# A change to a kernel

A Trainium2 kernel in raw Bass. Each change is traced through the code before it is run; then its result is given, and at the end why.

## The inputs

From the reference program:

~~~python
D_MODEL = 1024
BATCH = 1
SEQ = 256
DEPTH = 1
CONV_DIM = 512
CONV_WIDTH = 31
GLA_HEADS = 4
GLA_DK = 128
GLA_DV = 256
GLA_LOWRANK = 16
GLA_TAU = 16.0
GLA_CHUNK = 64
QK_DIM = GLA_HEADS * GLA_DK
V_DIM = GLA_HEADS * GLA_DV
N_BRANCH = 2
N_GROUPS = 4
EXPERTS_PER_GROUP = 8
N_EXPERTS = N_GROUPS * EXPERTS_PER_GROUP
TOP_K = 2
D_EXPERT = 512
EPS = 1e-6
N_MOD = 6
IN_SIZES = (2 * CONV_DIM, QK_DIM, QK_DIM, V_DIM, V_DIM, GLA_LOWRANK, N_BRANCH * D_MODEL)
IN_DIM = 2 * CONV_DIM + 2 * QK_DIM + 2 * V_DIM + GLA_LOWRANK + N_BRANCH * D_MODEL
DEPTH_2 = 2
D_MIX = D_MODEL
HEAD_DIM = 64
RWKV_WIDTH = D_MIX // 2
RWKV_HEADS = RWKV_WIDTH // HEAD_DIM
MOBA_WIDTH = D_MIX - RWKV_WIDTH
MOBA_HEADS = MOBA_WIDTH // HEAD_DIM
DECAY_LORA = 64
ICLR_LORA = 64
GATE_LORA = 128
RWKV_PROJ = 3 * RWKV_WIDTH + DECAY_LORA + ICLR_LORA + GATE_LORA
MOBA_PROJ = 3 * MOBA_WIDTH
D_PROJ = RWKV_PROJ + MOBA_PROJ
LNX_EPS = 64e-5
MOBA_BLOCK = 256
MOBA_TOPK = 3
MOBA_Q_CHUNK = 16
MEM_LEN = 256
def setup_inputs(seed=0):
    out = dict(first_inputs(seed))
    for name, value in second_inputs(seed + 1).items():
        if name != "x":
            out[name + "_2"] = value
    return out
def setup_inputs(seed=0):
    import zlib
    import numpy as np
    out = dict(_drawn_inputs(seed))
    spreads = {}
    factors = {'g_norm1': 3.083,
     'b_dw': 6.805,
     'g_conv_ln': 5.958,
     'b_conv_ln': 8.0,
     'b_conv_pw': 8.0,
     'b_a2': 8.0,
     'g_gla_norm': 5.902,
     'b_router_g': 8.0,
     'b_router_e': 8.0,
     'final_norm_g_2': 2.861,
     'ffn1_norm_g_2': 4.603,
     'mix_norm_g_2': 3.033,
     'rwkv_a0_2': 3.18,
     'rwkv_k_k_2': 4.798,
     'rwkv_k_a_2': 3.936,
     'rwkv_ln_g_2': 5.639,
     'rwkv_ln_b_2': 6.058,
     'xattn_norm_g_2': 8.0,
     'mem_norm_g_2': 8.0,
     'ffn2_norm_g_2': 5.871}
    for name, (base, spread) in spreads.items():
        noise = np.random.default_rng([zlib.crc32(name.encode()), seed]).standard_normal(out[name].shape)
        drawn = base * np.exp(spread * noise) if base else spread * noise
        out[name] = jnp.asarray(drawn.astype(out[name].dtype))
    for name, factor in factors.items():
        out[name] = (out[name] * factor).astype(out[name].dtype)
    return out
~~~

## The kernel

This version passes the check below. Parts that the changes do not touch are left out, as marked.

~~~python
import concourse.bass as bass
from concourse import mybir
from contextlib import ExitStack
import numpy as np
F32 = mybir.dt.float32
ALU = mybir.AluOpType
ACT = mybir.ActivationFunctionType
AX = mybir.AxisListType
P = 128
SEQ = 256
D = 1024
KD = D // P
NT = SEQ // P
# ... lines 14 to 17 left out
CONV_DIM, CONV_WIDTH = 512, 31
GH, GDK, GDV, LOWRANK, TAU = 4, 128, 256, 16, 16.0
NG, EPG, NE, DE = 4, 8, 32, 512
DEPTH_2 = 2
W = 512
HD = 64
NH = 8
RB = 32
# ... lines 26 to 29 left out
BIG = 1.0e30
VECTOR_STEPS = 87
# ... lines 32 to 44 stand in the diff
    c[:, EYE] = i == j
    for n in range(7):
# ... lines 47 to 53 stand in the diff
    c[:, ONES] = 1.0
    c[:, DESC] = P - j
    c[:, LOWER] = i > j
    return c
BUCKET_START = list(range(17)) + [21, 27, 35, 46, 59, 77, 99, 128, 166, 216]
NDIST = 3 * P
def bucket_onehot():
    out = np.zeros((RB, NDIST), np.float32)
# ... lines 62 to 90 left out
J1 = {key: j for j, key in enumerate(PIECES1)}
J_MOE = len(PIECES1)
N36 = NG + NE
COL_A1 = 2 * CONV_DIM + 2 * GH * GDK + 2 * GH * GDV
# ... lines 95 to 100 stand in the diff
UP_MOE, DOWN_MOE = 4 * PAIRS, 2 * PAIRS
def build(nc, a, out):
    ctx = ExitStack()
    with ctx:
        def sem(name):
            return ctx.enter_context(nc.semaphore(name))
        def sb(name, shape, where=None):
            return (where or ctx).enter_context(nc.sbuf_tensor(name, [P] + shape, F32))
        bank = [ctx.enter_context(nc.psum_tensor(f"bank{n}", [P, 512], F32)) for n in range(8)]
        x = sb("x", [NT, D])
        xT = sb("xT", [KD, SEQ])
        xs = sb("xs", [NT, D])
        ring = sb("ring", [SLOTS, SLOT])
        K = sb("K", [NCONST, P])
        neghalf = sb("neghalf", [8])
        ss = sb("ss", [8])
        ms = sb("ms", [8])
        rstd = sb("rstd", [8])
        eye = K[:, EYE, :]
# ... lines 120 to 125 left out
        x_ready = sem("x_ready")
        ss_ready = sem("ss_ready")
        ms_ready = sem("ms_ready")
        rstd_ready = sem("rstd_ready")
        xs_act = sem("xs_act")
        xs_dve = sem("xs_dve")
        tr_full = sem("tr_full")
        xT_act = sem("xT_act")
        xT_dve = sem("xT_dve")
# ... lines 135 to 139 left out
        def flat(t):
            return t.rearrange("p a b -> p (a b)")
        def slot_w(s, k, n):
            return ring[:, s, 0:k * n].rearrange("p (k n) -> p k n", k=k)
        class Steps:
# ... lines 145 to 149 left out
            def sync(self, back=0):
                self.eng.wait_ge(self.s, self.base + self.n - back)
            def loop(self, count, per, start=0):
                outer = self.base + self.n
                with self.eng.Fori(0, count) as i:
                    self.base, self.n = outer + i * per, 0
                    yield i
# ... lines 157 to 163 stand in the diff
            return row.rearrange("p (q k) -> p k q", k=KD) if before_moe(n) else row
        def norm_sums(act, n, src=None, ready=None):
            src = x if src is None else src
            for t in range(NT):
                if t == 1 and ready is not None:
                    act.wait_ge(x_ready, ready)
                last = nc.scalar.activation(xs[:, t, :], src[:, t, :], ACT.Square, accum_out=ss[:, t:t + 1])
            last.then_inc(ss_ready, 1)
            act.wait_ge(rstd_ready, n + 1)
            nc.scalar.activation(strided(xs[:, 0, :], n), by_chunk(src[:, 0, :], n), ACT.Copy,
                                 scale=rstd[:, 0:1]).then_inc(xs_act, 1)
        def norm_rstd(pool, n):
            pool.wait_ge(ss_ready, n + 1)
            pool.sem_inc(pool_passed, 1)
            nc.gpsimd.tensor_scalar(ms[:, 0:NT], ss[:, 0:NT], 1.0 / D, EPS, ALU.mult, ALU.add).then_inc(ms_ready, 1)
            pool.wait_ge(ms_ready, n + 1)
            nc.gpsimd.tensor_tensor(rstd[:, 0:NT], ms[:, 0:NT], neghalf[:, 0:NT], ALU.pow).then_inc(rstd_ready, 1)
        def norm_scale(dve, n, src=None):
            src = x if src is None else src
            dve.wait_ge(rstd_ready, n + 1)
            nc.vector.tensor_scalar(strided(xs[:, 1, :], n), by_chunk(src[:, 1, :], n), rstd[:, 1:2], None,
                                    ALU.mult).then_inc(xs_dve, 1)
        def transposes(pe, q, src):
            for b in range(KD // 2):
                for k in (2 * b, 2 * b + 1):
                    for t in range(NT):
                        last = nc.tensor.transpose(bank[b][:, (k % 2) * SEQ + t * P:(k % 2) * SEQ + (t + 1) * P],
# ... lines 191 to 198 stand in the diff
        def xT_by_act(act, q, scale, bias=None, dst=None):
            dst = xT if dst is None else dst
            for k in (0, 1, 4, 5):
                act.wait_ge(tr_full, 4 * q + k // 2 + 1)
                if bias is None:
                    last = nc.scalar.activation(dst[:, k, :], tr_bank(k), ACT.Copy, scale=scale[:, k:k + 1])
                else:
                    last = nc.scalar.activation(dst[:, k, :], tr_bank(k), ACT.Identity, scale=scale[:, k:k + 1],
                                                bias=bias[:, k:k + 1])
            last.then_inc(xT_act, 1)
        def xT_by_dve(dve, q, scale, bias=None, dst=None):
            dst = xT if dst is None else dst
            for k in (2, 3, 6, 7):
                dve.wait_ge(tr_full, 4 * q + k // 2 + 1)
                if bias is None:
                    last = nc.vector.tensor_scalar(dst[:, k, :], tr_bank(k), scale[:, k:k + 1], None, ALU.mult)
                else:
                    last = nc.vector.tensor_scalar(dst[:, k, :], tr_bank(k), scale[:, k:k + 1], bias[:, k:k + 1],
                                                   ALU.mult, ALU.add)
# ... lines 218 to 229 stand in the diff
        wa1 = sb("wa1", [KD, LOWRANK], mix)
        wa2 = sb("wa2", [512], mix)
        zpad = sb("zpad", [4, CONV_WIDTH - 1 + SEQ], mix)
        cz = sb("cz", [4, SEQ], mix)
        v = sb("v", [NT, D], mix)
        srT = sb("srT", [KD, SEQ], mix)
        AT = sb("AT", [3, GH * P], mix)
        tmp = sb("tmp", [2, 512], mix)
# ... lines 238 to 243 left out
        KS = sb("KS", [2, GH, SEQ], more_at)
        more_at.close()
# ... lines 246 to 251 stand in the diff
        rt = sb("rt", [NT, 128], moe)
        comb = sb("comb", [NT, NE + 2], moe)
        y = sb("y", [NT, D], moe)
        gf_row = sb("gf_row", [D], moe)
# ... lines 256 to 274 left out
        ada_taken = sem("ada_taken")
# ... lines 276 to 299 left out
        ogT_ready = sem("ogT_ready")
# ... lines 301 to 330 left out
        scattered = sem("scattered")
# ... lines 332 to 337 left out
        def taken(pe, g):
            if g in BY_DVE:
                pe.wait_ge(proj_dve, BY_DVE.index(g) + 1)
            else:
# ... lines 342 to 362 stand in the diff
        lw = sb("lw", [4, SEQ], mix2)
        cw = sb("cw", [4, SEQ], mix2)
# ... lines 365 to 372 left out
        moba = ExitStack()
        qm = sb("qm", [4, SEQ], moba)
        km = sb("km", [4, SEQ], moba)
        vm = sb("vm", [NT, W], moba)
        sm = sb("sm", [2, 384], moba)
        pmT = sb("pmT", [2, 384], moba)
# ... lines 379 to 384 stand in the diff
        Mrk = sb("Mrk", [3, 512], mats)
        Luk = sb("Luk", [3, 512], mats)
# ... lines 387 to 407 left out
        bias_dram = nc.dram_tensor("bias_by_distance", (NH, P, NDIST), F32)
        up_full = {s: sem(f"up_full{s}") for s in (1, 3)}
        mem_loaded = sem("mem_loaded")
        x_first = sem("x_first")
        ffn_out = sem("ffn_out")
        lc_loaded = sem("lc_loaded")
        bd_psum = sem("bd_psum")
        bd_ready = sem("bd_ready")
        bd_stored = sem("bd_stored")
# ... lines 417 to 492 left out
        def sync1(sp):
# ... lines 494 to 520 left out
            for j, key in enumerate(PIECES1):
# ... lines 522 to 527 left out
                if j == 3:
# ... lines 529 to 538 left out
                    sp.dma_start(ga2_row, a["b_ada"][0][5 * D:6 * D].partition_broadcast(P)).then_inc(rows_loaded, 16)
# ... lines 540 to 563 left out
        def pool1(pool):
            nc.gpsimd.memset(ones256[:, :], 1.0).then_inc(filled, 1)
            nc.gpsimd.memset(neghalf[:, :], -0.5).then_inc(filled, 1)
            nc.gpsimd.memset(zpad[:, :, 0:CONV_WIDTH - 1], 0.0).then_inc(filled, 1)
# ... lines 568 to 570 left out
            norm_rstd(pool, 0)
            pool.wait_ge(o_sq, 1)
# ... lines 573 to 579 stand in the diff
                pe.wait_ge(ada_acc, i + 1)
                if i:
                    pe.wait_ge(ada_taken, i)
                if i < 4:
                    for c in range(4):
                        last = nc.tensor.matmul(bank[5][:, c:c + 1], acc[:, i % 2, c * P:(c + 1) * P], ones[:, 0:1],
# ... lines 586 to 598 left out
            pe.wait_ge(xT_act, 1)
            pe.wait_ge(xT_dve, 1)
# ... lines 601 to 698 left out
            pe.wait_ge(ogT_ready, 1)
# ... lines 700 to 709 left out
            for half in range(2):
                s = wait_piece(pe, J1["out", half])
                w = slot_w(s, KD, 512)
                for t in range(NT):
                    for k in range(KD):
                        last = nc.tensor.matmul(bank[2 * half + t][:, :], sgT[:, k, t * P:(t + 1) * P], w[:, k, :],
                                                start=(k == 0), stop=(k == KD - 1))
# ... lines 717 to 722 stand in the diff
            norm_sums(act, 0)
            act.wait_ge(consts_loaded, 32)
            nc.scalar.activation(c_act[:, :], column(cols, C1, "c"), ACT.Silu).then_inc(c_ready, 1)
            act.wait_ge(mod_ready, 1)
            xT_by_act(act, 0, mcol[:, 1, :], mcol[:, 0, :])
# ... lines 728 to 730 left out
            for p in range(2):
                b = full(G_GT + p)
                nc.scalar.activation(flat(cz[:, 2 * p:2 * p + 2, :]), b[:, :], ACT.Sigmoid).then_inc(proj_act, 1)
            for p in range(2):
                b = full(G_Q + p)
                nc.scalar.activation(flat(qT[:, 2 * p:2 * p + 2, :]), b[:, :], ACT.Copy,
                                     scale=GDK ** -0.5).then_inc(proj_act, 1)
            b = full(G_A1)
            nc.scalar.activation(a1T[0:LOWRANK, :], b[0:LOWRANK, 0:SEQ], ACT.Copy).then_inc(proj_act, 1)
# ... lines 740 to 747 left out
            for g in range(G_V, G_R):
                b = full(g)
                half = (g - G_V) // 2
                nc.scalar.activation(v[:, (g - G_V) % 2, half * 512:(half + 1) * 512], b[:, :],
                                     ACT.Copy).then_inc(proj_act, 1)
            for g in range(G_R, G_GATES):
                b = full(g)
                m = 2 * (g - G_R)
                nc.scalar.activation(flat(srT[:, m:m + 2, :]), b[:, :], ACT.Silu).then_inc(proj_act, 1)
                if g == G_R + 1:
                    act.wait_ge(ln_var, 1)
                    nc.scalar.activation(tmp[:, 1, 0:SEQ], tmp[:, 0, 0:SEQ], ACT.Sqrt).then_inc(ln_rstd, 1)
                if g == G_R + 2:
                    act.wait_ge(ln_norm, 1)
                    for k in range(4):
                        last = nc.scalar.activation(cz[:, k, :], cz[:, k, :], ACT.Silu,
                                                    scale=column(cols, C1, "g_conv_ln")[:, k:k + 1],
                                                    bias=column(cols, C1, "b_conv_ln")[:, k:k + 1])
                    last.then_inc(zc_ready, 1)
            for g in range(G_GATES, G_N):
                b = full(g)
                m = 2 * (g - G_GATES)
                nc.scalar.activation(flat(sgT[:, m:m + 2, :]), b[:, :], ACT.Sigmoid).then_inc(proj_act, 1)
                l = g - G_GATES + 1
                act.wait_ge(dist_ready, l)
                nc.scalar.activation(flat(dec[:, :, :]), flat(dec[:, :, :]), ACT.Exp,
                                     scale=1.0 / TAU).then_inc(dec_ready, 1)
            for g in range(4):
                act.wait_ge(o_psum, g + 1)
                for c in range(2):
                    last = nc.scalar.activation(xs[:, g // 2, (2 * (g % 2) + c) * GDV:(2 * (g % 2) + c + 1) * GDV],
                                                bank[4 + g][:, c * GDV:(c + 1) * GDV], ACT.Square,
                                                accum_out=ss[:, 2 * g + c:2 * g + c + 1])
            last.then_inc(o_sq, 1)
            act.wait_ge(o_rstd, 1)
            for h in range(GH):
                last = nc.scalar.activation(xs[:, 0, h * GDV:(h + 1) * GDV],
# ... lines 785 to 794 stand in the diff
            def ada_sum(i):
                s = wait_piece(dve, J1["ada", i])
# ... lines 797 to 799 left out
                st(nc.vector.tensor_scalar(acc[:, i % 2, :], w[:, 0, :], c_act[:, 0:1], None, ALU.mult))
# ... lines 801 to 810 left out
            def ada_take(i):
                dve.wait_ge(ada_psum, i + 1)
                if i < 4:
                    nc.vector.tensor_copy(mcol[:, i // 2, (i % 2) * 4:(i % 2) * 4 + 4],
                                          bank[5][:, 0:4]).then_inc(ada_taken, 1)
                elif 6 <= i < 10:
                    hs = slice((i % 2) * 64, (i % 2) * 64 + 64)
                    nc.vector.tensor_copy(mcol[hs, (i - 2) // 2, :], bank[5][hs, 0:KD]).then_inc(ada_taken, 1)
                else:
# ... lines 820 to 822 left out
                    nc.vector.tensor_tensor(r, bank[5][:, :], r, ALU.add).then_inc(ada_taken, 1)
# ... lines 824 to 981 left out
            for k in range(KD):
                dve.wait_ge(tr_full, 4 + k // 2 + 1)
# ... lines 984 to 986 left out
            last.then_inc(ogT_ready, 1)
# ... lines 988 to 991 left out
            for g in range(4):
# ... lines 993 to 995 left out
                st(nc.vector.tensor_tensor(tmp[:, g % 2, :], bank[g][:, :], ga1_row[:, cs], ALU.mult))
                st.sync()
                ins = nc.vector.tensor_tensor(x[:, t, cs], x[:, t, cs], tmp[:, g % 2, :], ALU.add)
# ... lines 999 to 1018 stand in the diff
            nc.tensor.matmul(bank[5][:, NE:2 * NE], ones, sel[:, 0, :], start=False, stop=True)
# ... lines 1020 to 1025 stand in the diff
                tensor_gathered(pe)
            with pe.Else():
                tensor_dense(pe)
        def tensor_gathered(pe):
# ... lines 1030 to 1053 left out
            def turn(n):
# ... lines 1055 to 1060 left out
                for t in range(NT):
                    last = nc.tensor.transpose(bank[3][:, t * P:(t + 1) * P], whot[:, t, :], eye)
                last.then_inc(whotT_psum, 1)
            def scatter(par, stop=False):
                for t in range(NT):
# ... lines 1066 to 1071 stand in the diff
                pe.wait_ge(xg_act, n + 2)
                pe.wait_ge(xg_dve, n + 2)
# ... lines 1074 to 1098 left out
            pe.wait_ge(whotT_ready, PAIRS + 1)
            pe.wait_ge(ye_act, PAIRS + 1)
            pe.wait_ge(ye_dve, PAIRS + 1)
# ... lines 1102 to 1142 left out
        def scalar_moe(act):
            act.wait_ge(x_ready, 1)
# ... lines 1145 to 1153 left out
            with act.Else():
                with act.Fori(0, PAIRS) as n:
# ... lines 1156 to 1163 stand in the diff
                for k in range(4):
                    last = nc.scalar.activation(xg[:, k, :], bank[0][:, k * P:(k + 1) * P], ACT.Identity,
                                                scale=mcol[:, 3, k:k + 1], bias=mcol[:, 2, k:k + 1])
                last.then_inc(xg_act, 1)
            act.wait_ge(moe_taken, 1)
            nc.scalar.activation(ye[:, 0, :], y[:, 0, 0:512], ACT.Copy).then_inc(ye_act, 1)
            nc.scalar.activation(whotT[:, 1, :], y[:, 0, 0:NT * P], ACT.Copy).then_inc(whotT_ready, 1)
            gathered(0)
            with act.Fori(0, PAIRS // 2) as i:
                for q in range(2):
# ... lines 1174 to 1178 left out
                    nc.scalar.activation(hTg[:, :], bank[2][:, :], ACT.Copy).then_inc(hT_ready, 1)
                    act.wait_ge(whotT_psum, n + 1)
                    nc.scalar.activation(whotT[:, q, :], bank[3][:, 0:NT * P], ACT.Copy).then_inc(whotT_ready, 1)
                    act.wait_ge(hid_down, n * 2 + 2)
                    nc.scalar.activation(ye[:, 0, :], bank[0][:, :], ACT.Copy).then_inc(ye_act, 1)
        def vector_moe(dve, st):
# ... lines 1185 to 1191 stand in the diff
            st.sync()
            def first_max(values, width, top, hot, weight):
                st(nc.vector.tensor_reduce(top, values, AX.X, ALU.max))
                st.sync()
                st(nc.vector.tensor_tensor(hot, values, top.to_broadcast([P, NT, width]), ALU.is_equal))
                st.sync()
                st(nc.vector.tensor_tensor(hot, hot, K[:, DESC, 0:width].unsqueeze(1).to_broadcast([P, NT, width]),
# ... lines 1199 to 1207 left out
            top1, top2, gap, tot = rt[:, :, 48:49], rt[:, :, 49:50], rt[:, :, 64:65], rt[:, :, 65:66]
# ... lines 1209 to 1211 left out
            nc.vector.tensor_tensor(gexp, lgr, gtop.to_broadcast([P, NT, NG]), ALU.subtract).then_inc(gap_ready, 1)
# ... lines 1213 to 1257 left out
            few = dve.value_load(fits[0:1, 0:1], min_val=0, max_val=1)
            with dve.If(few > 0):
# ... lines 1260 to 1283 stand in the diff
                for t in range(NT):
                    last = nc.vector.tensor_tensor(
                        hot[:, t, :].rearrange("p (e c) -> p e c", e=2),
                        K[:, DESC, 0:CAP].unsqueeze(1).to_broadcast([P, 2, CAP]),
                        place[:, t, bass.ds(n * 2, 2)].unsqueeze(2).to_broadcast([P, 2, CAP]), ALU.is_equal)
# ... lines 1289 to 1312 left out
            for i in st.loop(PAIRS // 2, 4):
                for q in range(2):
# ... lines 1315 to 1320 left out
                    gathered(n + 1)
                    dve.wait_ge(whotT_psum, n + 1)
# ... lines 1323 to 1334 stand in the diff
                    dve.wait_ge(moe_silu, n * 4 + g + 1)
                    nc.vector.tensor_tensor(hT[:, g, :], sg[:, g % 2, :], bank[2 * (g % 2) + 1][:, :],
# ... lines 1337 to 1354 left out
                for g in range(4):
                    hidden(g)
# ... lines 1357 to 1365 stand in the diff
        assert PER_LAYER % SLOTS == 0
        def slot_of(j):
# ... lines 1368 to 1387 left out
        def sync2(sp):
# ... lines 1389 to 1399 left out
            def ffn(l, n):
# ... lines 1401 to 1459 left out
            with sp.Fori(0, DEPTH_2) as l:
# ... lines 1461 to 1467 left out
                for j, (w, c, width) in zip(js, mid, strict=True):
                    read(l, j - SLOTS)
# ... lines 1470 to 1490 stand in the diff
                norm_rstd(pool, l * 4 + 4)
                pool.wait_ge(lc_loaded, (l + 1) * 64)
                pool.wait_ge(xT_act, l * 4 + 4)
                pool.wait_ge(xT_dve, l * 4 + 4)
                pool.sem_inc(pool_passed, 1)
                nc.gpsimd.tensor_tensor(gm[:, :, :], memT[:, :, :],
                                        column(lc, C2, "mem_g").unsqueeze(2).to_broadcast([P, KD, SEQ]),
# ... lines 1498 to 1501 left out
                pool.dma_start(k_dram.ap(), flat(k_out[:, :, :])).then_inc(k_stored, 16)
                pool.wait_ge(kv_act, l * 8 + 8)
                pool.sem_inc(pool_passed, 1)
                pool.dma_start(v_dram.ap(), flat(v_out[:, :, :])).then_inc(v_stored, 16)
# ... lines 1506 to 1509 left out
                pool.dma_start(flat(kx[:, :, :]), k_dram.ap()).then_inc(kv_loaded, 16)
                pool.dma_start(flat(vx[:, :, :]), v_dram.ap()).then_inc(kv_loaded, 16)
# ... lines 1512 to 1518 stand in the diff
                pool.dma_start(lora[0:64, :], a["rwkv_w_up_2"][nxt]).then_inc(lc_loaded, 16)
                pool.dma_start(lora[64:P, :], a["rwkv_a_up_2"][nxt]).then_inc(lc_loaded, 16)
                pool.dma_start(gup[:, :], a["rwkv_g_up_2"][nxt]).then_inc(lc_loaded, 16)
            pool.dma_start(gf2_row[:, :], a["final_norm_g_2"].partition_broadcast(P)).then_inc(mem_loaded, 16)
# ... lines 1523 to 1533 stand in the diff
                pe.wait_ge(xT_act, l * 4 + (4 + 3 * n))
                pe.wait_ge(xT_dve, l * 4 + (4 + 3 * n))
                def up(g, par, i=None):
                    turn = 0 if i is None else i
# ... lines 1538 to 1804 left out
            def cross_attention(l):
# ... lines 1806 to 1837 left out
                def values(h):
                    pe.wait_ge(at_tc, l * N_AT + (NH + h + 1))
# ... lines 1840 to 1855 left out
            with pe.Fori(0, DEPTH_2) as l:
# ... lines 1857 to 1859 left out
                pe.wait_ge(xT_act, l * 4 + 5)
                pe.wait_ge(xT_dve, l * 4 + 5)
# ... lines 1862 to 1868 left out
                group_norm(l)
                cross_attention(l)
# ... lines 1871 to 1888 stand in the diff
                xT_by_act(act, l * 4 + 4 + 3 * n, gain)
                def silu(par, count):
                    act.wait_ge(hid_up, count)
                    nc.scalar.activation(fs[:, par, :], bank[2 * par][:, :], ACT.Silu).then_inc(hid_silu, 1)
                silu(0, f * FB + UP_MOE + 1)
                with act.Fori(0, FB // 2) as i:
# ... lines 1895 to 1901 stand in the diff
                    act.wait_ge(proj_full, l * MP + (G_N + m + 1))
                    b = bank[m % 8][:, :]
                    if m < 7:
                        nc.scalar.activation(flat(pT[:, 2 * m:2 * m + 2, :]), b, ACT.Copy).then_inc(proj_act, 1)
                    elif m < 11:
                        t, n = (qm, m - 7) if m < 9 else (km, m - 9)
                        nc.scalar.activation(flat(t[:, 2 * n:2 * n + 2, :]), b, ACT.Copy,
                                             scale=HD ** -0.5 if m < 9 else 1.0).then_inc(proj_act, 1)
                    else:
                        nc.scalar.activation(vm[:, m - 11, :], b, ACT.Copy).then_inc(proj_act, 1)
# ... lines 1912 to 1914 left out
                for k in range(4):
                    st(nc.scalar.activation(kk[:, k, :], pT[:, 4 + k, :], ACT.Copy,
                                            scale=column(lc, C2, "k_k")[:, k:k + 1]))
                st.sync()
                nc.scalar.activation(flat(cw[:, :, :]), flat(kk[:, :, :]), ACT.Square).then_inc(kk_sq, 1)
# ... lines 1920 to 1951 left out
                def expo(h):
# ... lines 1953 to 1956 left out
                    nc.scalar.activation(sm[:, h % 2, P:384], sm[:, h % 2, P:384], ACT.Exp,
                                         bias=small[:, 9 + o:10 + o],
                                         accum_out=small[:, 17 + o:18 + o]).then_inc(at_e, 1)
# ... lines 1960 to 1982 left out
                for hb in range(2):
                    r = l * 2 + hb
                    for idx, (_, _, _, _, by, n) in enumerate(MATS):
                        if by == "act":
                            act.wait_ge(mat_full, r * len(MATS) + (idx + 1))
                            dst = (Noff[:, :], Luk[:, 2, :], Mrb[:, 2, :], Mrk[:, 2, :])[n]
                            nc.scalar.activation(dst, bank[idx % 8][:, :], ACT.Copy).then_inc(mat_act, 1)
                    for n in range(4):
                        act.wait_ge(u_psum, r * 4 + (n + 1))
                        if n % 2 == 0:
                            nc.scalar.activation(Pm[:, n // 2, 0:256], bank[6][:, 0:256], ACT.Copy,
                                                 scale=-1.0).then_inc(u_taken, 1)
                        else:
                            nc.scalar.activation(U[:, n // 2, hb * 256:(hb + 1) * 256], bank[7][:, 0:256],
                                                 ACT.Copy).then_inc(u_taken, 1)
# ... lines 1998 to 2002 left out
                for n in range(2):
                    act.wait_ge(gn_xc, l * 2 + (n + 1))
                    nc.scalar.activation(xs[:, 0, n * 512:(n + 1) * 512], flat(xT[:, 2 * n:2 * n + 2, :]),
                                         ACT.Square).then_inc(gn_sq, 1)
                for n in range(2):
                    act.wait_ge(gn_var, l * 2 + (n + 1))
                    t = xs[:, 1, n * 512:(n + 1) * 512]
                    nc.scalar.activation(t, t, ACT.Sqrt).then_inc(gn_rs, 1)
                for k in range(4):
                    act.wait_ge(gn_norm, l * 2 + (k // 2 + 1))
                    last = nc.scalar.activation(xT[:, k, :], xT[:, k, :], ACT.Identity,
                                                scale=column(lc, C2, "ln_g")[:, k:k + 1],
                                                bias=column(lc, C2, "ln_b")[:, k:k + 1])
# ... lines 2016 to 2022 stand in the diff
                    act.wait_ge(xq_psum, l * 4 + (g + 1))
                    nc.scalar.activation(flat(qx[:, 2 * g:2 * g + 2, :]), bank[g][:, :], ACT.Copy).then_inc(xq_act, 1)
                def expo(h):
                    act.wait_ge(at_max, l * N_AT + (NH + h + 1))
                    if h >= 2:
                        act.wait_ge(at_t, l * N_AT + (NH + h - 1))
                    for t in range(NT):
                        ts = slice(t * SEQ, (t + 1) * SEQ)
                        o = 4 * (h % 2) + t
                        last = nc.scalar.activation(sx[:, h % 2, ts], bank[4 + h % 2][:, ts], ACT.Exp,
                                                    bias=xsm[:, o:o + 1], scale=XHD ** -0.5,
                                                    accum_out=xsm[:, o + 2:o + 3])
                    last.then_inc(at_e, 1)
                def out(h):
                    act.wait_ge(at_o, l * N_AT + (NH + h + 1))
                    nc.scalar.activation(flat(xT[:, 2 * h:2 * h + 2, :]), bank[h][:, :], ACT.Copy).then_inc(xa_oc, 1)
                expo(0)
                for h in range(XH):
                    if h + 1 < XH:
                        expo(h + 1)
                    act.wait_ge(at_t, l * N_AT + (NH + h + 1))
                    if h >= 2:
                        act.wait_ge(at_o, l * N_AT + (NH + h - 1))
                    nc.scalar.activation(pxT[:, h % 2, :], bank[6 + h % 2][:, :], ACT.Copy).then_inc(at_tc, 1)
# ... lines 2047 to 2049 left out
            for l in st.loop(DEPTH_2, 4):
                ffn(l, 0)
# ... lines 2052 to 2069 stand in the diff
                if n == 0:
                    dve.wait_ge(lc_loaded, (l + 1) * 64)
                norm_scale(dve, e)
                xT_by_dve(dve, e, column(lc, C2, ("ffn1_g", "ffn2_g")[n]))
# ... lines 2074 to 2081 left out
                for t in range(NT):
# ... lines 2083 to 2090 left out
                    if t == 0:
                        last.then_inc(x_first, 1)
                last.then_inc(x_ready, 1)
                dve.wait_ge(x_ready, e)
            def add_tokens(b0, done, count, e):
                for g in range(4):
                    half, t = g // 2, g % 2
                    cs = slice(half * 512, (half + 1) * 512)
                    dve.wait_ge(done, count + (g + 1))
                    last = nc.vector.tensor_tensor(x[:, t, cs], x[:, t, cs], bank[b0 + g][:, :], ALU.add)
                    if g == 2:
                        last.then_inc(x_first, 1)
                last.then_inc(x_ready, 1)
                dve.wait_ge(x_ready, e)
            def mixer(l):
# ... lines 2106 to 2267 left out
                nc.vector.tensor_tensor(xT[:, 0:4, :], xT[:, 0:4, :], gT[:, :, :], ALU.mult).then_inc(ycat, 1)
                add_tokens(4, out_psum, l * 8 + 4, l * 4 + 5)
            def cross(l):
                norm_scale(dve, l * 4 + 6)
                xT_by_dve(dve, l * 4 + 6, column(lc, C2, "xattn_g"))
                def maxima(h):
                    dve.wait_ge(at_s, l * N_AT + (NH + h + 1))
# ... lines 2275 to 2281 left out
                def probs(h):
                    dve.wait_ge(at_e, l * N_AT + (NH + h + 1))
# ... lines 2284 to 2296 left out
            for l in st.loop(DEPTH_2, VECTOR_STEPS):
                ffn(l, 0)
                mixer(l)
                cross(l)
                ffn(l, 1)
            norm_scale(dve, 12)
            dve.wait_ge(xs_act, 13)
            dve.wait_ge(xs_dve, 13)
            dve.wait_ge(mem_loaded, 64)
            for t in range(NT):
                last = nc.vector.tensor_tensor(x[:, t, :], xs[:, t, :], gf2_row[:, :], ALU.mult)
            last.then_inc(x_ready, 1)
        block = ctx.enter_context(nc.Block())
        @block.sync
        def _(sp):
            sync1(sp)
            sync2(sp)
            sp.wait_ge(x_ready, 12)
# ... lines 2315 to 2359 left out
    arrays["cols2"] = np.concatenate([tiles(i[second[n]].reshape(DEPTH_2, -1)) for n in C2], axis=2)
# ... lines 2361 to 2370 left out
~~~

## The check

Each version is built for the chip and then run in the instruction-level simulator with its race detector on. The run must end, and the outputs must be finite and agree with the reference within bounds. A version can fail by a data race, a semaphore race, a deadlock, NaN or inf, wrong values, a read of memory that it has not written, or a refusal by the build. The simulator fills memory that was never written with NaN and refuses most reads of bytes that still belong to an earlier tile.

## Change 1, to the kernel above

~~~diff
--- before.py
+++ after.py
@@ -32,13 +32,13 @@
 EYE = 0
 LEV = 1
 LEVT = 8
-UPPER = 15
-UPPER_EQ = 16
-HEADS = 17
-ONES = 18
-DESC = 19
-LOWER = 20
-NCONST = 21
+UPPER = 9
+UPPER_EQ = 10
+HEADS = 11
+ONES = 12
+DESC = 13
+LOWER = 14
+NCONST = 15
 def const_tiles():
     i, j = np.arange(P)[:, None], np.arange(P)[None, :]
     c = np.zeros((P, NCONST, P), np.float32)
@@ -47,7 +47,8 @@
         s = 1 << n
         lev = (i // (2 * s) == j // (2 * s)) & (i % (2 * s) < s) & (j % (2 * s) >= s)
         c[:, LEV + n] = lev
-        c[:, LEVT + n] = lev.T
+        if n == 0:
+            c[:, LEVT] = lev.T
     c[:, UPPER] = i < j
     c[:, UPPER_EQ] = i <= j
     c[:, HEADS] = i // HD == j // HD
@@ -95,6 +96,7 @@
 COL_GATES = COL_A1 + LOWRANK
 PROJ_COLS = [512 * n for n in range(8)] + [COL_GATES + 512 * n for n in range(4)]
 U_BLOCK2 = [sum(1 for j in range(J_MOE) if j % SLOTS == s) for s in range(SLOTS)]
+N_MEM, N_ROUTER, N_FINAL = 1, 2, 3
 PAIRS = NE // 2
 PIECES = 12
 HALF = SLOT // 2
@@ -157,7 +159,9 @@
                     assert self.n == per, (self.n, per)
                 self.base, self.n = outer + count * per, 0
         def before_moe(n):
-            return isinstance(n, int) and n == 1
+            return isinstance(n, int) and n == N_ROUTER
+        def scaled_rows(n):
+            return n + 1 if isinstance(n, int) and n < N_FINAL else n
         def strided(row, n):
             return row.rearrange("p (k q) -> p k q", k=KD) if before_moe(n) else row
         def by_chunk(row, n):
@@ -191,8 +195,8 @@
                                                    src[:, t, k * P:(k + 1) * P], eye)
                 last.then_inc(tr_full, 1)
         def norm_transposes(pe, n, q):
-            pe.wait_ge(xs_act, n + 1)
-            pe.wait_ge(xs_dve, n + 1)
+            pe.wait_ge(xs_act, scaled_rows(n))
+            pe.wait_ge(xs_dve, scaled_rows(n))
             transposes(pe, q, xs)
         def tr_bank(k):
             return bank[k // 2][:, (k % 2) * SEQ:(k % 2 + 1) * SEQ]
@@ -218,12 +222,12 @@
             last.then_inc(xT_dve, 1)
         ph1 = ExitStack()
         ones256 = sb("ones256", [SEQ], ph1)
+        acc = sb("acc", [2, 512], ph1)
+        rows = sb("rows", [4, D], ph1)
+        ga1_row, ga2_row, shf_row, scf_row = (rows[:, n, :] for n in range(4))
         cols = sb("cols", [NC1], ph1)
         c_act = sb("c_act", [KD], ph1)
         mcol = sb("mcol", [4, KD], ph1)
-        acc = sb("acc", [2, 512], ph1)
-        rows = sb("rows", [4, D], ph1)
-        ga1_row, ga2_row, shf_row, scf_row = (rows[:, n, :] for n in range(4))
         brow = sb("brow", [N36], ph1)
         wr = sb("wr", [KD, N36], ph1)
         mix = ExitStack()
@@ -246,6 +250,10 @@
         more = sb("more", [4, HALF], mix)
         sgT = sb("sgT", [2 * KD, SEQ], mix)
         a1T = tmp[:, 1, 0:SEQ]
+        mem = srT[:, :, :].rearrange("p (t a) s -> p t (a s)", t=NT)
+        relT = v[:, 1, 0:NH]
+        onehot = v[:, 1, P:P + NDIST]
+        bydist = tmp[:, 0, 0:NDIST]
         mix.close()
         moe = ExitStack()
         lg = sb("lg", [NT, N36], moe)
@@ -342,21 +350,13 @@
                 pe.wait_ge(proj_act, BY_ACT.index(g) + 1)
         ph2 = ExitStack()
         lc = sb("lc", [NC2], ph2)
+        gap = sb("gap", [168], ph2)
         memT = sb("memT", [KD, SEQ], ph2)
         biasT = sb("biasT", [NH, SEQ], ph2)
-        lora = sb("lora", [W], ph2)
-        gup = sb("gup", [W], ph2)
-        pre = ExitStack()
-        below = sb("below", [18408], pre)
-        mem = sb("mem", [NT, D], pre)
-        relT = sb("relT", [NH], pre)
-        onehot = sb("onehot", [NDIST], pre)
-        bydist = sb("bydist", [NDIST], pre)
-        gf2_row = sb("gf2_row", [D], pre)
-        pre.close()
         ffn = ExitStack()
         fh = sb("fh", [2, 512], ffn)
         fs = sb("fs", [2, 512], ffn)
+        gf2_row = sb("gf2_row", [D], ffn)
         ffn.close()
         mix2 = ExitStack()
         pT = sb("pT", [14, SEQ], mix2)
@@ -379,6 +379,8 @@
         gm = sb("gm", [KD, SEQ], moba)
         k_out = sb("k_out", [KD, SEQ], moba)
         v_out = sb("v_out", [NT, D], moba)
+        lora = sb("lora", [W], moba)
+        gup = sb("gup", [W], moba)
         moba.close()
         mats = ExitStack()
         Mrb = sb("Mrb", [3, 512], mats)
@@ -573,7 +575,22 @@
             nc.gpsimd.tensor_scalar(ms[:, :], ss[:, :], 1.0 / GDV, EPS, ALU.mult, ALU.add).then_inc(o_ms, 1)
             pool.wait_ge(o_ms, 1)
             nc.gpsimd.tensor_tensor(rstd[:, :], ms[:, :], neghalf[:, 0:8], ALU.pow).then_inc(o_rstd, 1)
-            norm_rstd(pool, 1)
+            pool.wait_ge(ogT_ready, 1)
+            pool.dma_start(mem, a["mem_2"][0].rearrange("(t p) d -> p t d", p=P)).then_inc(mem_loaded, 16)
+            pool.dma_start(relT[0:RB, :], a["rel_bias"]).then_inc(mem_loaded, 16)
+            pool.dma_start(onehot[0:RB, :], a["bucket_onehot"]).then_inc(mem_loaded, 16)
+            norm_rstd(pool, N_MEM)
+            norm_rstd(pool, N_ROUTER)
+            pool.wait_ge(x_ready, 1)
+            nc.gpsimd.memset(bydist[0:NH, SEQ:NDIST], -BIG).then_inc(bd_ready, 1)
+            pool.dma_start(lc[:, :], a["cols2"][0]).then_inc(lc_loaded, 16)
+            pool.dma_start(lora[0:64, :], a["rwkv_w_up_2"][0]).then_inc(lc_loaded, 16)
+            pool.dma_start(lora[64:P, :], a["rwkv_a_up_2"][0]).then_inc(lc_loaded, 16)
+            pool.dma_start(gup[:, :], a["rwkv_g_up_2"][0]).then_inc(lc_loaded, 16)
+            pool.wait_ge(bd_ready, 2)
+            pool.dma_start(bias_dram.ap(), bydist[0:NH, :].unsqueeze(1).to_broadcast([NH, P, NDIST])
+                           ).then_inc(bd_stored, 16)
+            pool.wait_ge(bd_stored, 16)
         def tensor1(pe):
             pe.wait_ge(consts_loaded, 32)
             def ada_mm(i):
@@ -717,6 +734,18 @@
                     last.then_inc(out_psum, 1)
             for i in (14, 15):
                 ada_mm(i)
+            pe.wait_ge(xs_act, scaled_rows(N_MEM))
+            pe.wait_ge(xs_dve, scaled_rows(N_MEM))
+            for b in range(KD // 2):
+                if MEM_BANK[b] == 5:
+                    pe.wait_ge(ada_taken, 16)
+                for k in (2 * b, 2 * b + 1):
+                    for t in range(NT):
+                        last = nc.tensor.transpose(
+                            bank[MEM_BANK[b]][:, (k % 2) * SEQ + t * P:(k % 2) * SEQ + (t + 1) * P],
+                            mem[:, t, k * P:(k + 1) * P], eye)
+                last.then_inc(tr_full, 1)
+        MEM_BANK = (4, 6, 7, 5)
         def scalar1(act):
             st = Steps(act, act_steps)
             act.wait_ge(x_loaded, 16)
@@ -785,10 +814,24 @@
                                             bank[4 + h // 2][:, (h % 2) * GDV:(h % 2 + 1) * GDV], ACT.Copy,
                                             scale=rstd[:, h:h + 1])
             last.then_inc(o_normed, 1)
+            act.wait_ge(mem_loaded, 48)
+            for t, junk in enumerate((flat(cz[:, :, :]), flat(zpad[:, :, :])[:, 0:D])):
+                last = nc.scalar.activation(junk, mem[:, t, :], ACT.Square, accum_out=ss[:, t:t + 1])
+            last.then_inc(ss_ready, 1)
+            act.wait_ge(rstd_ready, N_MEM + 1)
+            for t, done in enumerate((xs_act, xs_dve)):
+                nc.scalar.activation(mem[:, t, :], mem[:, t, :], ACT.Copy, scale=rstd[:, t:t + 1]).then_inc(done, 1)
             act.wait_ge(x_ready, 1)
-            norm_sums(act, 1)
+            norm_sums(act, N_ROUTER)
             act.wait_ge(mod_ready, 2)
-            xT_by_act(act, 2, mcol[:, 3, :], mcol[:, 2, :])
+            xT_by_act(act, 3, mcol[:, 3, :], mcol[:, 2, :])
+            for b, done in enumerate((None, xT_act, None, xT_dve)):
+                act.wait_ge(tr_full, 8 + b + 1)
+                last = nc.scalar.activation(flat(memT[:, 2 * b:2 * b + 2, :]), bank[MEM_BANK[b]][:, :], ACT.Copy)
+                if done is not None:
+                    last.then_inc(done, 1)
+            act.wait_ge(bd_psum, 1)
+            nc.scalar.activation(bydist[0:NH, 0:SEQ], bank[6][0:NH, 0:SEQ], ACT.Copy).then_inc(bd_ready, 1)
             return st
         def vector1(dve):
             st = Steps(dve, dve_steps)
@@ -999,20 +1042,25 @@
                 st(ins) if g < 3 else ins.then_inc(x_ready, 1)
             for i in (14, 15):
                 ada_take(i)
-            norm_scale(dve, 1)
+            norm_scale(dve, N_ROUTER)
             dve.wait_ge(ada_taken, 16)
             modulation(1, "sh2", "sc2", "g_norm2")
-            xT_by_dve(dve, 2, mcol[:, 3, :], mcol[:, 2, :])
+            xT_by_dve(dve, 3, mcol[:, 3, :], mcol[:, 2, :])
             return st
         def tensor_moe(pe):
-            norm_transposes(pe, 1, 2)
+            norm_transposes(pe, N_ROUTER, 3)
             pe.wait_ge(xT_act, 2)
             pe.wait_ge(xT_dve, 2)
             for t in range(NT):
                 for k in range(KD):
-                    last = nc.tensor.matmul(bank[4][:, t * 64:t * 64 + N36], xT[:, k, t * P:(t + 1) * P], wr[:, k, :],
+                    last = nc.tensor.matmul(bank[0][:, t * 64:t * 64 + N36], xT[:, k, t * P:(t + 1) * P], wr[:, k, :],
                                             start=(k == 0), stop=(k == KD - 1))
             last.then_inc(router_psum, 1)
+            pe.wait_ge(xT_act, 3)
+            pe.wait_ge(xT_dve, 3)
+            pe.wait_ge(mem_loaded, 48)
+            nc.tensor.matmul(bank[6][0:NH, 0:NDIST], relT[0:RB, :], onehot[0:RB, :],
+                             start=True, stop=True).then_inc(bd_psum, 1)
             pe.wait_ge(sel_ready, 1)
             nc.tensor.matmul(bank[5][:, 0:NE], K[:, UPPER, :], sel[:, 0, :], start=True, stop=True)
             nc.tensor.matmul(bank[5][:, NE:2 * NE], K[:, UPPER, :], sel[:, 1, :], start=True, stop=False)
@@ -1020,6 +1068,7 @@
             nc.tensor.matmul(bank[5][:, 2 * NE:3 * NE], ones, sel[:, 0, :], start=True, stop=False)
             nc.tensor.matmul(bank[5][:, 2 * NE:3 * NE], ones, sel[:, 1, :], start=False,
                              stop=True).then_inc(place_psum, 1)
+            pe.wait_ge(bd_ready, 2)
             pe.wait_ge(fits_ready, 1)
             few = pe.value_load(fits[0:1, 0:1], min_val=0, max_val=1)
             with pe.If(few > 0):
@@ -1066,6 +1115,8 @@
                     for half in range(2):
                         last = nc.tensor.matmul(bank[4 + 2 * t + half][:, :], whotT[:, par, t * P:(t + 1) * P],
                                                 ye[:, half, :], start=False, stop=stop)
+                    if stop and t == 0:
+                        last.then_inc(scattered, 1)
                 last.then_inc(scattered, 1)
             def down(n):
                 pe.wait_ge(hT_ready, n + 1)
@@ -1156,8 +1207,13 @@
                     for g in range(4):
                         act.wait_ge(dense_up, n * 4 + g + 1)
                         nc.scalar.activation(sg[:, g % 2, :], bank[2 * (g % 2)][:, :], ACT.Silu).then_inc(moe_silu, 1)
-            act.wait_ge(x_ready, 2)
-            norm_sums(act, 2)
+            for t in range(NT):
+                if t == 0:
+                    act.wait_ge(x_first, 1)
+                else:
+                    act.wait_ge(x_ready, 2)
+                last = nc.scalar.activation(xs[:, t, :], x[:, t, :], ACT.Square, accum_out=ss[:, t:t + 1])
+            last.then_inc(ss_ready, 1)
         def scalar_gathered(act):
             def gathered(n):
                 act.wait_ge(xg_psum, n * 2 + 1)
@@ -1185,7 +1241,7 @@
             dve.wait_ge(x_ready, 1)
             dve.wait_ge(router_psum, 1)
             for t in range(NT):
-                st(nc.vector.tensor_tensor(lg[:, t, :], bank[4][:, t * 64:t * 64 + N36], brow[:, :], ALU.add))
+                st(nc.vector.tensor_tensor(lg[:, t, :], bank[0][:, t * 64:t * 64 + N36], brow[:, :], ALU.add))
             nc.vector.memset(y[:, :, :], 0.0).then_inc(moe_taken, 1)
             st(nc.vector.memset(comb[:, :, NE:], 0.0))
             st(nc.vector.memset(place[:, :, NE:], 0.0))
@@ -1260,24 +1316,22 @@
                 vector_gathered(dve)
             with dve.Else():
                 vector_dense(dve, Steps(dve, branch_steps))
+            dve.wait_ge(x_ready, 2)
+            dve.wait_ge(rstd_ready, N_FINAL + 1)
+            for t in range(NT):
+                st(nc.vector.scalar_tensor_tensor(out=y[:, t, :], in0=x[:, t, :], scalar=rstd[:, t:t + 1],
+                                                  in1=scf_row, op0=ALU.mult, op1=ALU.mult))
+                st.sync()
+                nc.vector.tensor_tensor(x[:, t, :], y[:, t, :], shf_row,
+                                        ALU.add).then_inc((x_first, x_ready)[t], 1)
+            dve.wait_ge(x_ready, 3)
+        def final_gain(dve, st):
             dve.wait_ge(gf_loaded, 16)
             st(nc.vector.scalar_tensor_tensor(out=scf_row, in0=scf_row, scalar=1.0, in1=gf_row[:, :],
                                               op0=ALU.add, op1=ALU.mult))
+        def add_experts(dve, st, t):
             st.sync()
-            nc.vector.tensor_tensor(x[:, :, :], x[:, :, :], y[:, :, :], ALU.add).then_inc(x_ready, 1)
-            dve.wait_ge(x_ready, 2)
-            norm_scale(dve, 2)
-            dve.wait_ge(xs_act, 3)
-            dve.wait_ge(xs_dve, 3)
-            for t in range(NT):
-                st(nc.vector.tensor_tensor(y[:, t, :], xs[:, t, :], scf_row, ALU.mult))
-            st.sync()
-            for t in range(NT):
-                last = nc.vector.tensor_tensor(x[:, t, :], y[:, t, :], shf_row, ALU.add)
-                if t == 0:
-                    last.then_inc(x_first, 1)
-            last.then_inc(x_ready, 1)
-            dve.wait_ge(x_ready, 3)
+            nc.vector.tensor_tensor(x[:, t, :], x[:, t, :], y[:, t, :], ALU.add).then_inc((x_first, x_ready)[t], 1)
         def vector_gathered(dve):
             st = Steps(dve, branch_steps)
             def one_hot(n):
@@ -1323,12 +1377,13 @@
                     weighted(n + 1)
                     dve.wait_ge(hid_down, n * 2 + 2)
                     nc.vector.tensor_copy(ye[:, 1, :], bank[1][:, :]).then_inc(ye_dve, 1)
-            dve.wait_ge(scattered, PAIRS + 1)
+            final_gain(dve, st)
             for t in range(NT):
+                dve.wait_ge(scattered, PAIRS + 1 + t)
                 for half in range(2):
                     cs = slice(half * 512, (half + 1) * 512)
                     st(nc.vector.tensor_tensor(y[:, t, cs], bank[4 + 2 * t + half][:, :], ga2_row[:, cs], ALU.mult))
-            st.sync()
+                add_experts(dve, st, t)
         def vector_dense(dve, st):
             for n in st.loop(PAIRS, 6):
                 def hidden(g):
@@ -1357,9 +1412,10 @@
                 for e in range(2):
                     take(e)
             dve.wait_ge(moe_taken, NE + 1)
+            final_gain(dve, st)
             for t in range(NT):
                 st(nc.vector.tensor_tensor(y[:, t, :], y[:, t, :], ga2_row, ALU.mult))
-            st.sync()
+                add_experts(dve, st, t)
         J_FFN1, J_MIX, J_KV, J_MIXOUT, J_XQ, J_XO, J_FFN2 = 0, 22, 30, 35, 37, 39, 42
         PER_LAYER = 64
         J_SKIPPED = (29, 34, 41)
@@ -1470,21 +1526,8 @@
                     load(slot_of(j), w[l][:, c:c + width].rearrange("(k p) n -> p k n", p=P), KD, width)
                 ffn(l, 1)
         def pool2(pool):
-            pool.wait_ge(x_ready, 1)
-            pool.dma_start(mem[:, :, :], a["mem_2"][0].rearrange("(t p) d -> p t d", p=P)).then_inc(mem_loaded, 16)
-            pool.dma_start(relT[0:RB, :], a["rel_bias"]).then_inc(mem_loaded, 16)
-            pool.dma_start(onehot[0:RB, :], a["bucket_onehot"]).then_inc(mem_loaded, 16)
-            norm_rstd(pool, 2)
+            norm_rstd(pool, N_FINAL)
             pool.wait_ge(x_ready, 3)
-            pool.dma_start(lc[:, :], a["cols2"][0]).then_inc(lc_loaded, 16)
-            pool.dma_start(lora[0:64, :], a["rwkv_w_up_2"][0]).then_inc(lc_loaded, 16)
-            pool.dma_start(lora[64:P, :], a["rwkv_a_up_2"][0]).then_inc(lc_loaded, 16)
-            pool.dma_start(gup[:, :], a["rwkv_g_up_2"][0]).then_inc(lc_loaded, 16)
-            norm_rstd(pool, 3)
-            pool.wait_ge(bd_ready, 1)
-            pool.dma_start(bias_dram.ap(), bydist[0:NH, :].unsqueeze(1).to_broadcast([NH, P, NDIST])
-                           ).then_inc(bd_stored, 16)
-            pool.wait_ge(bd_stored, 16)
             src = bass.AP(bias_dram, P - 1, [[NDIST - 1, P], [P * NDIST, NH], [1, SEQ]])
             pool.dma_start(biasT[:, :, :], src).then_inc(bias_loaded, 16)
             with pool.Fori(0, DEPTH_2) as l:
@@ -1512,7 +1555,8 @@
                 norm_rstd(pool, l * 4 + 6)
                 norm_rstd(pool, l * 4 + 7)
                 pool.wait_ge(kv_loaded, (l + 1) * 32)
-                pool.wait_ge(x_ready, l * 4 + 7)
+                pool.wait_ge(xT_act, l * 4 + 7)
+                pool.wait_ge(xT_dve, l * 4 + 7)
                 pool.sem_inc(pool_passed, 1)
                 nxt = 1
                 pool.dma_start(lc[:, :], a["cols2"][nxt]).then_inc(lc_loaded, 16)
@@ -1523,11 +1567,6 @@
             norm_rstd(pool, 12)
             pool.wait_ge(lc_loaded, 3 * 64)
         def tensor2(pe):
-            norm_transposes(pe, 3, 3)
-            pe.wait_ge(mem_loaded, 48)
-            nc.tensor.matmul(bank[4][0:NH, 0:NDIST], relT[0:RB, :], onehot[0:RB, :],
-                             start=True, stop=True).then_inc(bd_psum, 1)
-            pe.wait_ge(bd_ready, 1)
             def ffn(l, n):
                 f = l * 2 + n
                 j0 = (J_FFN1, J_FFN2)[n]
@@ -1871,18 +1910,10 @@
                 norm_transposes(pe, l * 4 + 7, l * 4 + 7)
                 ffn(l, 1)
         def scalar2(act, st):
-            act.wait_ge(mem_loaded, 48)
-            act.wait_ge(x_ready, 3)
-            norm_sums(act, 3, mem)
-            for k in (0, 1, 4, 5):
-                act.wait_ge(tr_full, 12 + k // 2 + 1)
-                last = nc.scalar.activation(memT[:, k, :], tr_bank(k), ACT.Copy)
-            last.then_inc(xT_act, 1)
-            act.wait_ge(tr_full, 16)
             def ffn(l, n):
                 f = l * 2 + n
                 gain = column(lc, C2, ("ffn1_g", "ffn2_g")[n])
-                act.wait_ge(x_first, l * 4 + 1 + 3 * n)
+                act.wait_ge(x_first, l * 4 + 2 + 3 * n)
                 if n == 0:
                     act.wait_ge(lc_loaded, (l + 1) * 64)
                 norm_sums(act, l * 4 + 4 + 3 * n, ready=l * 4 + 3 + 3 * n)
@@ -1895,7 +1926,7 @@
                     silu(1, f * FB + i * 2 + (UP_MOE + 2))
                     silu(0, f * FB + i * 2 + (UP_MOE + 3))
             def mixer(l):
-                act.wait_ge(x_first, l * 4 + 2)
+                act.wait_ge(x_first, l * 4 + 3)
                 norm_sums(act, l * 4 + 5, ready=l * 4 + 4)
                 xT_by_act(act, l * 4 + 5, column(lc, C2, "mix_g"))
                 def take(m):
@@ -2016,7 +2047,7 @@
                     if k % 2:
                         last.then_inc(gn_aff, 1)
             def cross(l):
-                act.wait_ge(x_first, l * 4 + 3)
+                act.wait_ge(x_first, l * 4 + 4)
                 norm_sums(act, l * 4 + 6, ready=l * 4 + 5)
                 xT_by_act(act, l * 4 + 6, column(lc, C2, "xattn_g"))
                 for g in range(4):
@@ -2052,18 +2083,9 @@
                 mixer(l)
                 cross(l)
                 ffn(l, 1)
-            act.wait_ge(x_first, 9)
+            act.wait_ge(x_first, 10)
             norm_sums(act, 12, ready=11)
         def vector2(dve, st):
-            dve.wait_ge(mem_loaded, 48)
-            norm_scale(dve, 3, mem)
-            for k in (2, 3, 6, 7):
-                dve.wait_ge(tr_full, 12 + k // 2 + 1)
-                last = nc.vector.tensor_copy(memT[:, k, :], tr_bank(k))
-            last.then_inc(xT_dve, 1)
-            dve.wait_ge(bd_psum, 1)
-            st(nc.vector.tensor_copy(bydist[0:NH, 0:SEQ], bank[4][0:NH, 0:SEQ]))
-            nc.vector.memset(bydist[0:NH, SEQ:NDIST], -BIG).then_inc(bd_ready, 1)
             def ffn(l, n):
                 f = l * 2 + n
                 e = l * 4 + 4 + 3 * n
~~~

### Trace

1. The diff, in order.
   - Constants: `UPPER`..`LOWER` move to 9..14, `NCONST` becomes 15, and LEVT keeps one tile.
   - Norm numbering: `N_MEM, N_ROUTER, N_FINAL = 1, 2, 3`. `before_moe` follows N_ROUTER. `scaled_rows` sets the xs_act/xs_dve count that `norm_transposes` waits for.
   - SBUF: `acc` and `rows` move forward in ph1. `mem`, `relT`, `onehot`, `bydist` become views of srT, v, tmp. `gap` is added, and `gf2_row`, `lora`, `gup` move.
   - pool1: memory loads, two norm_rstd calls, a memset, the lc/lora/gup loads, and the bias_dram store.
   - tensor1: memory transposes into banks 4, 6, 7, 5. scalar1: memory norm, memT, bydist.
   - vector1/tensor_moe: q becomes 3, the router uses bank 0, and the distance matmul uses bank 6.
   - MoE tail: `scattered` is split, x_first/x_ready are per t, and the final norm has no xs stage.
   - Part 2: memory code is removed, x_first waits are raised by one, and the pool reload waits on xT_act/xT_dve.

2. Constant indices. LEV occupies 1..7, LEVT 8, and the rest 9..14, so 15 tiles fit. `c[:, LEVT]` is filled at n == 0. Whether any reader uses LEVT + n with n > 0 is in left-out lines; nothing printed does.

3. ss_ready, ms_ready, rstd_ready. Norm 0 gives 1. The memory norm's `last.then_inc(ss_ready, 1)` gives 2, `norm_sums(act, N_ROUTER)` gives 3, and the explicit Square pair at the end of scalar_moe gives 4. The pool waits n + 1 for n = 0, 1, 2, 3 in that order. Readers wait `rstd_ready, N_MEM + 1` = 2, then 3, then `N_FINAL + 1` = 4. Norm 4 then expects 5. These counts agree.

4. Is rstd overwritten while still read? Both memory scalings run on ScalarE before the router sums that raise ss_ready to 3. ScalarE is a strict FIFO, and the increment rides on the last Square. For the final norm, DVE's router `norm_scale` precedes its x_first increment, which ScalarE awaits before the sums. Both reuses are ordered.

5. tr_full. Transposes q = 0 and 1 give 8. Memory transposes give 9..12, matching `act.wait_ge(tr_full, 8 + b + 1)`. Router q = 3 gives 13..16, matching `4 * q + k // 2 + 1`. Phase two starts at q = 4, waiting for 17. The removed `norm_transposes(pe, 3, 3)` is replaced one for one.

6. xT_act and xT_dve. After q0 each is 1, and after the router each is 2. ScalarE's memT copies at b = 1 and b = 3 raise xT_act and xT_dve to 3. Could xT_dve reach 2 by ScalarE's increment in place of DVE's? ScalarE makes the memory increment after its own router part, while DVE may still be writing. `pe.wait_ge(xT_act, 2); pe.wait_ge(xT_dve, 2)` lets PE read xT chunks 2, 3, 6, 7. ScalarE waits only on tr_full 9..12 and its own work, so its xT_dve increment can arrive before DVE's. This is a possible semaphore race: different increments can meet the wait for 2. No printed ordering puts DVE's increment first. Only xT_dve is exposed, since both xT_act increments come from one engine.

7. The same question for xs_act and xs_dve. ScalarE raises both for memory. The router's xs_dve comes from DVE after `rstd_ready, 3`, which needs ScalarE's router sums, queued after the memory scalings. That order is closed by ss_ready 3.

8. x_first and x_ready. add_experts at t = 0 raises x_first to 1, and at t = 1 x_ready to 2. The final modulation raises them to 2 and 3. ffn at l = 0 waits x_first 2, mixer 3, cross 4, second ffn 5. At l = 1 the waits are 6, 7, 8, 9, and the end waits 10. Increments are 2 + 8 = 10. x_ready reaches 3 + 8 = 11 before norm 12. These agree.

9. scattered. The stop call increments after t = 0 and again at the end, giving PAIRS + 1 and PAIRS + 2. The reader waits `PAIRS + 1 + t`. The count fits.

10. xs_act totals, by hand. Norm 0 gives 1, memory 2, router 3. The N_FINAL code has only Square activations with ss_ready; its DVE side uses `scalar_tensor_tensor` straight from x. Neither raises xs_act or xs_dve, so both stay at 3. Norm 4 gives 4, and `scaled_rows(4)` is 4. Layer 0 norms 5, 6, 7 give 5, 6, 7; layer 1 norms 8..11 give 8..11, with matching waits. Norm 12 gives 12: `norm_sums(act, 12, ready=11)` adds one to xs_act, and `norm_scale(dve, 12)` adds one to xs_dve.

11. Which waits go with the removed increment? `norm_transposes` is remapped. The last block of vector2 is printed, and no hunk changes it: `dve.wait_ge(xs_act, 13)` and `dve.wait_ge(xs_dve, 13)`. Before the change the norms 0..12 made 13 increments. Now there are 12. Could a left-out line supply another? The remapped PE waits follow exactly n for n ≥ 4, consistent with one increment per norm and no extra. DVE therefore stops at `xs_act, 13`; x_ready never reaches 12, and SP stays at `sp.wait_ge(x_ready, 12)`.

12. Remaining places. The memory writes into srT, cz and zpad rest on left-out consumers and on the gf_row load time; nothing printed decides them. If NC2 + 168 is 256, memT covers acc and ga1_row only: both are finished once x_ready is 1 and PE has passed `ada_mm(15)`. Bank 5 is guarded by `ada_taken, 16`. The distance matmul into bank 6 waits xT_act/xT_dve 3, after memT's copies. bydist goes to DRAM before biasT, through `bd_stored`. The pool reload waits 7 on both xT counters, after the last lc gain reads of ffn2. The scalar_tensor_tensor operands are SBUF tensors with a [P, 1] scalar, which are legal.

13. Weighing. The xT_dve concern is possible and earlier, but rests on timing or on how the detector judges two incrementers. The count of 12 against a wait for 13 holds on every schedule. The forecast is a hang at the very end: Vector waits for a scaled-rows increment that the final MoE norm no longer makes.

Verdict before the run: it deadlocks (chance of passing: 3 in 100).

### Result

The version failed with a semaphore race.

~~~text
SemaphoreRace: PE (I-1572) waits for semaphore $116 xT_dve >= 2, which can be met by Activation (I-4375) (incremented it to 2) and also by DVE (I-5857) (incremented it to 3): on hardware the wait may pass after either.
~~~

## Trying a fix

Step 6 found this: PE's `xT_dve >= 2` can be met by Activation's `memT` increment (to 2) before DVE's router increment (to 3). ScalarE must wait for DVE's increment before its own. Step 11's stale waits for 13, against 12 increments, are mended too.

~~~diff
--- before.py
+++ after.py
@@ -827,4 +827,6 @@
             xT_by_act(act, 3, mcol[:, 3, :], mcol[:, 2, :])
             for b, done in enumerate((None, xT_act, None, xT_dve)):
+                if b == 3:
+                    act.wait_ge(xT_dve, 2)
                 act.wait_ge(tr_full, 8 + b + 1)
                 last = nc.scalar.activation(flat(memT[:, 2 * b:2 * b + 2, :]), bank[MEM_BANK[b]][:, :], ACT.Copy)
@@ -2323,6 +2325,6 @@
                 ffn(l, 1)
             norm_scale(dve, 12)
-            dve.wait_ge(xs_act, 13)
-            dve.wait_ge(xs_dve, 13)
+            dve.wait_ge(xs_act, 12)
+            dve.wait_ge(xs_dve, 12)
             dve.wait_ge(mem_loaded, 64)
             for t in range(NT):
~~~

DVE's router increment now has to bring `xT_dve` to 2 before ScalarE can raise it to 3, so PE's wait for 2 has one source. DVE needs only router transposes and modulation, neither of which depends on `memT`, so no cycle arises. The last norm brings both scaled-row counters to 12, which the end now awaits. The remaining risk is an overlap between the new views of `srT`, `v` and `tmp` and tiles in left-out lines. Chance of passing: 84 in 100.

The patched version passed the check.

The patched version passes, though it was not run on a chip. The added wait cures the race: DVE's increment must come before ScalarE's last one. It also keeps ScalarE's b = 3 copy, and not only its increment, behind DVE's router part. The change of 13 to 12 was not run alone, so the hang rests on the count. DVE's router part also follows its own `norm_scale`, which waits for `rstd_ready` at 3 and so for ScalarE's router sums. Those stand before the `memT` copies in ScalarE's program, so the added wait still closes no cycle.

## Why change 1 failed

The deciding rule, that a wait must not be satisfiable by either of two unordered increments, is the message's. An increment that the wait did not count is safe when it is ordered after the wait, or after the increments that the wait counted. The patch gives the second kind of order.

The overview page of the Trainium skill says that engines run in parallel and meet only through semaphores, so on a chip PE could start the router matmul while DVE still writes xT chunks 2, 3, 6, 7. That could give wrong router logits; it was not run on a chip. In the old kernel `vector2` made the memory increment of xT_dve on DVE itself, so one queue kept the order.

The trace in hindsight. Step 6 was right and decided the case. Step 13 went wrong by ranking the race below the hang because it "rests on timing or on how the detector judges two incrementers". Two increments with no order between them, either of which can meet the wait, are enough for a failure of the check. The wait also comes earlier: it stands in `tensor_moe`, while `dve.wait_ge(xs_act, 13)` stands at the end of `vector2`, so the run ended before the hang could show.

The count in steps 10 and 11 agrees with the patched version, which waits for 12 and ends; the hang itself was not run. Step 12's layout remark on memT is conditional on a value of NC2 that is not printed.

To carry over. When work that raises a semaphore moves to another engine, check each wait on that semaphore: an increment that the wait does not count must be ordered after the wait, or after the increments that it does count. A race at an early wait can end the run before a hang at the end shows.
